# A change to a kernel

A Trainium2 kernel in raw Bass. Each change is traced through the code before it is run; then its result is given, and at the end why.

## The inputs

From the reference program:

~~~python
D_MODEL = 1024
BATCH = 1
SEQ = 256
DEPTH = 2
N_MIXERS = 2
N_ATTN_LAYERS = (DEPTH + 1) // 2
N_RET_LAYERS = DEPTH // 2
NORM_EPS = 1e-6
N_NORMS = 6
D_FF = 2816
DILATED_GROUPS = ((128, 1), (512, 4), (2048, 16))
N_GROUPS = len(DILATED_GROUPS)
H_A = 16
DH_A = 64
D_A = H_A * DH_A
ATTN_IN_COLS = N_GROUPS * 3 * D_A
BLK = 64
NEG_INF = -1e30
NUM_BUCKETS = 32
REL_MAX_DISTANCE = 1024
H_R = 4
DK_R = D_MODEL // H_R
DV_R = 2 * D_MODEL // H_R
D_V = H_R * DV_R
RET_IN_COLS = 2 * H_R * DK_R + 3 * D_V
RET_CHUNK = 128
ROPE_BASE = 10000.0
MEM_LEN = 256
ROPE_THETA = 10000.0
EPS = 1e-6
Q_BLOCK = 128
MAX_POS_OFFSET = 4096
DIFF_HEADS = 8
DIFF_HEAD_DIM = 64
DIFF_V_DIM = 2 * DIFF_HEAD_DIM
DIFF_QK_W = DIFF_HEADS * 2 * DIFF_HEAD_DIM
DIFF_V_W = DIFF_HEADS * DIFF_V_DIM
MLA_HEADS = 8
MLA_Q_LORA = 384
MLA_KV_LORA = 256
MLA_NOPE_DIM = 64
MLA_ROPE_DIM = 32
MLA_V_DIM = 64
MLA_QK_DIM = MLA_NOPE_DIM + MLA_ROPE_DIM
MLA_V_W = MLA_HEADS * MLA_V_DIM
CROSS_HEADS = 4
def setup_inputs(seed=0):
    out = dict(first_inputs(seed))
    for name, value in second_inputs(seed + 1).items():
        if name != "x":
            out[name + "_2"] = value
    return out
def setup_inputs(seed=0):
    import zlib
    import numpy as np
    out = dict(_drawn_inputs(seed))
    spreads = {}
    factors = {'mem_2': 2.929,
     'g_mix_2': 8.0,
     'b_gate_2': 8.0,
     'diff_q_gain_2': 8.0,
     'diff_k_gain_2': 8.0,
     'diff_out_gain_2': 47.954,
     'mla_qa_gain_2': 8.0,
     'mla_kva_gain_2': 8.0,
     'mla_q_gain_2': 8.0,
     'mla_k_gain_2': 8.0,
     'mem_gain_2': 8.0,
     'w_mem_kv_2': 2.776,
     'cross_q_gain_2': 8.0,
     'cross_k_gain_2': 8.0,
     'w_cross_o_2': 2.859,
     'g_mlp_2': 6.009}
    for name, (base, spread) in spreads.items():
        noise = np.random.default_rng([zlib.crc32(name.encode()), seed]).standard_normal(out[name].shape)
        drawn = base * np.exp(spread * noise) if base else spread * noise
        out[name] = __import__('jax').numpy.asarray(drawn.astype(out[name].dtype))
    for name, factor in factors.items():
        out[name] = (out[name] * factor).astype(out[name].dtype)
    return out
~~~

## The kernel

This version passes the check below. Parts that the changes do not touch are left out, as marked.

~~~python
from collections import deque
from dataclasses import dataclass, field
import math
import numpy as np
import concourse.bass as bass
from concourse import mybir
from concourse.alu_op_type import AluOpType as ALU
F32 = mybir.dt.float32
F32R = mybir.dt.float32r
BF16 = mybir.dt.bfloat16
I32 = mybir.dt.int32
ACT = mybir.ActivationFunctionType
AX = mybir.AxisListType
P = 128
# ... lines 15 to 38 left out
CROSS_H, CROSS_D = 4, 128
THETA = 10000.0
LAYERS = 2
BLOCK = 512
TILE = 1024
RAW, SPLIT = 4, 4
SKEW = 4
MEM_TILES = 2 * DC * BLOCK // TILE
REL_W = SEQ + P
# ... lines 48 to 67 left out
        n, step = (SEQ, 1) if g == 0 else (OF_CLASS, CLASSES)
# ... lines 69 to 89 left out
def two_pi_parts():
    parts, rest = [], 2 * math.pi
    for bits in (9, 9, 11):
        step = 2.0 ** (math.floor(math.log2(abs(rest))) - bits + 1)
# ... lines 94 to 103 left out
        self.at, self.count = {}, {}
    def mark(self, sem, *names, by=1):
        n = self.count[id(sem)] = self.count.get(id(sem), 0) + by
        for name in names:
            assert name not in self.at, name
            self.at[name] = (sem, n)
        return sem, by
    def of(self, *name):
        while name not in self.at:
            yield None
        return self.at[name]
# ... lines 115 to 117 left out
    def wait_ge(self, sem, n):
        if self.met.get(id(sem), 0) < n:
            self.met[id(sem)] = n
            self.e.wait_ge(sem, n)
class Ring:
    def __init__(self, ev, items):
        self.ev, self.free, self.held, self.given = ev, deque((item, None) for item in items), {}, {}
# ... lines 125 to 130 left out
    def of(self, *name):
        while name not in self.held:
            yield None
        return self.held[name]
    def give(self, event, *name):
        self.free.append((self.held[name], event))
STEP = "step"
@dataclass
class Transposed:
# ... lines 140 to 143 left out
    def parts(self, half, k):
# ... lines 145 to 154 left out
class Joined:
    some: list
    per: int
    def parts(self, half, k):
# ... lines 159 to 215 left out
class Head:
# ... lines 217 to 232 left out
    raw: object = None
# ... lines 234 to 285 left out
        for _ in range(len(gens)):
# ... lines 287 to 309 left out
        for _ in side:
            pass
    return result
class Kernel:
    def __init__(self, nc, a, stages):
        self.nc, self.a, self.stages = nc, a, stages
        self.ev, self.plan = Events(), []
        self.top = nc.sbuf_base
        psum = nc.alloc_psum_tensor("banks", [P, 8, BLOCK], F32)
        self.banks = Ring(self.ev, [psum[:, b, :] for b in range(8)])
        sem = nc.alloc_semaphore
        self.pe_done, self.act_done = sem("pe_done"), sem("act_done")
        self.dve_done, self.pool_done = sem("dve_done"), sem("pool_done")
        self.w_landed = [sem(f"w_landed{i}") for i in range(RAW)]
        self.w_hi_made, self.w_lo_made, self.w_lo_pool = sem("w_hi_made"), sem("w_lo_made"), sem("w_lo_pool")
# ... lines 325 to 333 left out
        self.raw = [self.sbuf(f"w_raw{i}", [P, TILE]) for i in range(RAW)]
        self.w_hi = [self.sbuf(f"w_hi{i}", [P, TILE], F32R) for i in range(SPLIT)]
        self.w_lo = [self.sbuf(f"w_lo{i}", [P, TILE], F32R) for i in range(SPLIT)]
# ... lines 337 to 341 left out
        at = self.room(2 * DC * SEQ * 4)
# ... lines 343 to 353 left out
        self.causal = self.sbuf("causal", [P, REL_W])
# ... lines 355 to 377 left out
        at = (self.top + 31) // 32 * 32
# ... lines 379 to 387 left out
    def put_t(self, name, kib, chunks):
        at, size = self.big + int(kib * 1024), chunks * SEQ * 4
        assert kib * 1024 + 2 * size <= self.big_bytes, (name, kib)
        hi, lo = (self.nc.alloc_sbuf_tensor_at(f"{name}_{n}", [P, chunks, HALVES, P], F32R, offset=at + m * size) for m, n in enumerate(("hi", "lo")))
        return Transposed(name, hi, lo)
# ... lines 393 to 406 left out
        dst, bank = e.dst[:, f, :], bank[:, 0:SEQ]
# ... lines 408 to 419 left out
    def step(self, *what):
        self.plan.append(what)
# ... lines 422 to 439 left out
    def tile_used(self, i):
        if i == self.hold_at or self.held:
            self.held.append(i + SPLIT)
        else:
            self.split(i + SPLIT)
    def hold_last(self, tiles):
        self.hold_at = len(self.tiles) + tiles - 1
    def release(self, some=SPLIT):
# ... lines 448 to 459 left out
    def block(self, xt, w, rows, c0, n, first=0, skew=False, then=None):
# ... lines 461 to 463 left out
        for k0 in range(0, chunks, per):
            nk = min(per, chunks - k0)
            t = Tile(view[:, k0:k0 + nk, c0:c0 + n], nk, n, b, k0)
# ... lines 467 to 469 left out
                yield from self.tile(t, "mm", then if k0 + per >= chunks else None)
# ... lines 471 to 476 left out
    def pair_of_blocks(self, xt, *of):
        bs = [self.new_block(xt, 0, DC, BLOCK) for _ in of]
        tiles, nk = [], TILE // BLOCK
        for k0 in range(0, DC, nk):
            for b, (w, c0) in zip(bs, of):
                view = w.rearrange("(k p) n -> p k n", p=P)
                tiles.append(Tile(view[:, k0:k0 + nk, c0:c0 + BLOCK], nk, BLOCK, b, k0))
        at, turned, parts, end = len(self.tiles), *self.skewed
        self.skewed = None
        self.tiles += tiles[0:SKEW]
        for n in range(SKEW):
            if n == SKEW - 1:
                turned(1, 0)
                parts()
            self.step("mm", at + n, 0)
            yield
        for n in range(SKEW):
            self.step("mm", at + n, 1)
            yield
            self.split(at + n + SPLIT)
# ... lines 497 to 499 left out
        end()
        for t in tiles[SKEW:]:
            yield from self.tile(t, "mm")
# ... lines 503 to 517 left out
    def whole_blocks(self, xt, *of, paired=False, then=None):
        nk = TILE // SEQ
# ... lines 520 to 522 left out
        for k0 in range(0, DC, nk):
            for b, (w, c0) in zip(bs, of):
                view = w.rearrange("(k p) n -> p k n", p=P)
                yield from self.tile(Tile(view[:, k0:k0 + nk, c0:c0 + SEQ], nk, SEQ, b, k0), "mm_whole", then if k0 + nk == DC else None)
# ... lines 527 to 546 left out
    def project(self, xt, w, rows, n, dst, start=0, after=(), first=0):
        made = [[] for _ in range(HALVES)]
        for c0, m in column_blocks(n):
            def leave(b):
                for half in range(HALVES):
                    self.step("evac", Evac(b, half, self.by_turns(), dst[:, half, c0:c0 + m], list(after)))
                    made[half].append(("evac", b.uid, half))
            yield from self.block(xt, w, rows, start + c0, m, first, then=leave)
        return made
    def pause(self, tiles, polls=16):
        until = len(self.tiles) + tiles
        for _ in range(polls):
# ... lines 559 to 561 left out
    def turn(self, src, dst, half, chunks, after, dst_after=(), flip=False, gain=None):
# ... lines 563 to 566 left out
        dst, bank = z[:, c0:c0 + n, part, :], bank[:, 0:n * P]
        return (dst.rearrange("p k (i c s) -> p s k c i", s=2, c=2)[:, t.half],
                bank.rearrange("p (k c u i) -> p u k c i", k=n, c=2, u=HALVES)[:, part])
    def turn_heads(self, src, dst, heads, after, dst_after=(), gain=None):
# ... lines 571 to 577 left out
    def order(self):
# ... lines 579 to 582 left out
        for i in range(1, RAW):
# ... lines 584 to 586 left out
        for n, (kind, i, j) in enumerate(self.stages):
# ... lines 588 to 598 left out
    def feed_skewed(self):
# ... lines 600 to 610 left out
        def parts():
# ... lines 612 to 614 left out
        def end():
# ... lines 616 to 622 left out
        for n, (kind, i) in enumerate(self.tail):
# ... lines 624 to 633 left out
        self.skewed = turned, parts, end
    def begin(self, st):
        return Transposed(f"x{st}", *self.xt_parts), self.next_gain(), {}
    def feed(self, between=None):
# ... lines 638 to 658 left out
        def all_parts():
            for c in range(2):
                for half in range(HALVES):
                    part(half, c)
            self.second_part = tiles + MEM_TILES - 1, turns
        def second():
            part(0, 1)
            part(1, 1)
            self.release(1)
# ... lines 668 to 673 stand in the diff
            self.tok_after = [[self.feed_turned]] * HALVES
            self.row_means = [self.stat(1) for _ in range(HALVES)]
            for half in range(HALVES):
                self.step("rows", st, half, list(self.x_event[half]), self.stat(2), self.stat(1), self.row_means[half])
        if begun:
            self.second_part = len(self.tiles) + 1, second
            return
        if between:
            tiles = len(self.tiles)
# ... lines 683 to 685 left out
            end()
# ... lines 687 to 690 left out
        if not self.tiles:
            self.held = list(range(SPLIT))
# ... lines 693 to 702 left out
    def last_normed(self, xt, w, rows, factor, turned=None, rows_out=False):
# ... lines 704 to 714 left out
        for c, (c0, m) in enumerate(column_blocks(D)):
# ... lines 716 to 803 left out
    def block_by_parts(self, xt, w, rows, turned):
        view, nk = w.rearrange("(k p) n -> p k n", p=P), TILE // BLOCK
        b = self.new_block(xt, 0, rows // P, BLOCK)
        tiles = [Tile(view[:, k0:k0 + nk, 0:BLOCK], nk, BLOCK, b, k0) for k0 in range(0, rows // P, nk)]
        for n, t in enumerate(tiles):
            if n != 1:
                yield from self.tile(t, "mm")
# ... lines 811 to 819 left out
            self.split(used + SPLIT)
# ... lines 821 to 883 left out
    def attention(self, heads, per_bank, by_whom, done, paired=False, ready=None):
        n = len(heads)
        for place, h in enumerate(heads):
            h.per_bank, h.place = per_bank, place % per_bank
            h.group = (by_whom, heads[place - h.place].uid)
        for i in range(n + 2):
            if i < n:
                if ready:
                    yield from ready(i)
                if heads[i].bias is None:
                    heads[i].raw = self.stat(2)
# ... lines 895 to 917 left out
        for _ in range(4):
# ... lines 919 to 930 left out
    def dilated(self, i, j):
# ... lines 932 to 934 left out
        pairs = [(self.put(f"da_qt{n}", at, [P, DC, SEQ]), self.put(f"da_kt{n}", at + 8, [P, DC, SEQ])) for n, at in enumerate((16, 72))]
# ... lines 936 to 955 left out
        def first_values():
            bs = yield from self.pair_of_blocks(self.xt, (w_in, 2 * D), (w_in, 2 * D + BLOCK))
            for n, b in enumerate(bs):
# ... lines 959 to 993 left out
        def made(g, *c0s):
            return [e for c0 in c0s for kind in ("qt", "kt") for e in got[kind, g, c0]]
        def dense():
# ... lines 997 to 1007 left out
            def turned(n):
                c0 = n * DH_A // SEQ * SEQ
                yield from need(("qt", 0, c0), ("kt", 0, c0))
                heads[n].after = made(0, c0) + got["v", 0, 0] + got["v", 0, BLOCK]
# ... lines 1012 to 1016 left out
        def by_classes(before, g, first):
            c0, quick = first * DH_A, (g, first) == (NG - 1, OCT)
            yield from need(*((kind, g, c1) for kind in ("qt", "kt") for c1 in (c0, c0 + SEQ)))
            at = slice(g * H_A + first, g * H_A + first + OCT)
            o = Oct(self.new(), g, first, *pairs[g % 2], vs[g % 2], nmax[:, at, :], den[:, at, :], self.stat(2 * OCT), made(g, c0, c0 + SEQ), [])
# ... lines 1022 to 1113 left out
        for _ in range(2 * SKEW):
            yield
        for part in range(7):
# ... lines 1117 to 1126 left out
    def retention(self, i, j):
# ... lines 1128 to 1144 left out
        def qkv():
            bs = yield from self.pair_of_blocks(self.xt, (w_in, 0), (w_in, BLOCK))
            got["q"] = [[] for _ in range(HALVES)]
            for c, b in enumerate(bs):
# ... lines 1149 to 1220 left out
    def angles(self):
# ... lines 1222 to 1225 left out
        self.ang, self.turns, self.red = (self.put(n, 49 + 0.5 * m, [P, HALVES, nf]) for m, n in enumerate(("ang", "turns", "reduced")))
        self.step("angles_in", self.x_event[0] + self.x_event[1])
        for _ in range(8):
            yield
        self.step("angles")
        for which in range(2):
# ... lines 1232 to 1249 left out
    def head_norm(self, z, heads, d, after, factor=1.0):
# ... lines 1251 to 1282 left out
        for _ in range(6):
# ... lines 1284 to 1307 left out
    def mix(self, layer, _):
# ... lines 1309 to 1316 left out
        gates = [self.put(f"mx_gate{L}{n}", at, [P, HALVES, D]) for n, at in enumerate((0, 8, 16))]
# ... lines 1318 to 1376 left out
        def merge(n, g, xt, name, rows, first):
# ... lines 1378 to 1381 left out
            view, nk = a[name][layer].rearrange("(k p) n -> p k n", p=P), TILE // BLOCK
            for c, (c0, m) in enumerate(column_blocks(D)):
                b = self.new_block(xt, first, rows // P, m)
                tiles = [Tile(view[:, k0:k0 + nk, c0:c0 + m], nk, m, b, k0) for k0 in range(0, rows // P, nk)]
                for t in tiles[:-1]:
                    yield from self.tile(t, "mm")
# ... lines 1388 to 1398 left out
                self.split(used + SPLIT)
# ... lines 1400 to 1419 left out
        def diff_keys():
            made = []
            for c0, m in column_blocks(D):
                yield from need(("k", c0))
                made += yield from self.leave_normed(got["k", c0], k, c0, DIFF_D)
            turned = []
            for half in range(HALVES):
                turned.append(diff_turned("k", k, half, self.tables[1], made))
                yield
            yield from turn_named("kt", lambda half, c: k[:, half, c * P:(c + 1) * P], kt, DC, turned)
        def memory_keys():
            made = yield from self.leave_normed(got["ck", 0], ck, 0, CROSS_D)
            yield from turn_named("ckt", lambda half, c: ck[:, half, c * P:(c + 1) * P], ckt, CROSS_H, made, [mem_turned])
# ... lines 1433 to 1480 left out
        made = {"cross": [], "mla": [], "diff": []}
        def head(at, **what):
            return Head(self.new(), nmax=nmax[:, at, :], den=den[:, at, :], **what)
        def heads_of(kind):
# ... lines 1485 to 1496 left out
            if kind == "diff":
                for h in range(DIFF_H):
                    for m in range(2):
                        r = slice(m * DIFF_D, (m + 1) * DIFF_D)
# ... lines 1501 to 1504 left out
        def divided(kind, dst, dv, per_bank, first):
            def done(h, h0):
                out = dst[:, :, h0 * dv:(h0 + per_bank) * dv].rearrange("p s (h d) -> p s h d", h=per_bank)
                self.step("divide", h, den[:, first + h0:first + h0 + per_bank, :], out, self.stat(2 * per_bank))
                made[kind].append(("divided", h.uid))
            return done
        def diff_done(h, h0):
            self.step("diff", h, den[:, h0:h0 + 2, :], o_diff[:, h0 // 2, :, :], lam, layer, self.stat(4))
            made["diff"].append(("diffed", h.uid))
# ... lines 1514 to 1518 left out
        def outputs():
# ... lines 1520 to 1526 left out
            for kind, o, c0 in (("cross", o_cross, 4), ("mla", o_mla, 0)):
                for half in range(HALVES):
                    self.turn(lambda h, c, o=o: o[:, 1 - h, c * P:(c + 1) * P], mc_t, half, [(c0 + c, c) for c in range(4)], made[kind], [got["mla", "vals"]])
                turned_out.update((1, c0 + c) for c in range(4))
                yield
        def diff_outputs():
            yield from need(("diff", "vals"))
            for half in range(HALVES):
                z = o_diff[:, :, 1 - half, :]
                t = yield from self.head_norm(z, DIFF_H, 2 * DIFF_D, made["diff"], 1.0 - lam_init)
# ... lines 1537 to 1556 left out
        self.split(used + SPLIT)
        drive(self.last_plain(merged_t, a["w_out_2"][layer], D, turned=merged_turn))
def sp_program(k):
    sp, q, ev = k.nc.sync, Queue(k.nc.sync), k.ev
    for what, *of in k.plan:
# ... lines 1562 to 1566 left out
        if what == "load":
            i, = of
            t = k.tiles[i]
            dst = k.raw[i % RAW][:, 0:t.nk * t.n].rearrange("p (k n) -> p k n", k=t.nk)
            if i >= RAW:
                q.wait_ge(*(yield from ev.of("w_lo", i - RAW)))
            sp.dma_start(dst, t.view).then_inc(*ev.mark(k.w_landed[i % RAW], ("w_raw", i), by=16))
        if what == "split":
            i = of[0] + RAW
            if i < len(k.tiles):
                t = k.tiles[i]
                dst = k.raw[i % RAW][:, 0:t.nk * t.n].rearrange("p (k n) -> p k n", k=t.nk)
                q.wait_ge(*(yield from ev.of("w_lo", i - RAW)))
                sp.dma_start(dst, t.view).then_inc(*ev.mark(k.w_landed[i % RAW], ("w_raw", i), by=16))
        if what == "store":
            half, c, x_event = of
            cols = slice(c * BLOCK, (c + 1) * BLOCK)
            q.wait_ge(*(yield from ev.of(*x_event)))
            q.wait_ge(*(yield from ev.of("masks")))
            sp.dma_start(k.out[0, half * P:(half + 1) * P, cols], k.x[:, half, cols]).then_inc(*ev.mark(k.out_stored, ("out", half, c), by=16))
        yield STEP
    q.wait_ge(*(yield from ev.of("out", HALVES - 1, 1)))
def pe_program(k):
# ... lines 1590 to 1595 stand in the diff
        return bank
    for what, *of in k.plan:
        if what == "setup":
            bank = yield from bank_for("fill", "setup")
            nothing = k.probs.free[0][0]
            q.wait_ge(*(yield from ev.of("fill_ready")))
            for _ in range(4):
                mm = pe.matmul(bank[:, 0:REL_W], nothing[:, 0:P], nothing[:, 0:REL_W], start=True, stop=True)
            mm.then_inc(*ev.mark(k.pe_done, ("filled", "setup")))
            banks.give(ev.at["filled", "setup"], "fill", "setup")
# ... lines 1606 to 1608 left out
        if what == "mm":
            i, *some = of
            t = k.tiles[i]
            b, hi, lo = t.block, k.w_hi[i % SPLIT], k.w_lo[i % SPLIT]
            last = t.k0 + t.nk == b.chunks
            if t.k0 == 0:
                for half in some or range(HALVES):
                    yield from bank_for("blk", b.uid, half)
            q.wait_ge(*(yield from ev.of("w_lo", i)))
            if some:
                half, = some
                bank = banks.held["blk", b.uid, half][:, 0:t.n]
                for j in range(t.nk):
                    c = t.k0 + j
                    q.wait_ge(*(yield from ev.of(*b.xt.event_hi(half, b.first + c))))
                    xh, _ = b.xt.parts(half, b.first + c)
                    pe.matmul(bank, xh, hi[:, j * t.n:(j + 1) * t.n], start=(c == 0), stop=False)
                    pe.matmul(bank, xh, lo[:, j * t.n:(j + 1) * t.n], start=False, stop=False)
                for j in range(t.nk):
                    c = t.k0 + j
                    q.wait_ge(*(yield from ev.of(*b.xt.event(half, b.first + c))))
                    _, xl = b.xt.parts(half, b.first + c)
                    mm = pe.matmul(bank, xl, hi[:, j * t.n:(j + 1) * t.n], start=False, stop=(c == b.chunks - 1))
                over = [("tile", i)] if half == HALVES - 1 else []
                if last or over:
                    mm.then_inc(*ev.mark(k.pe_done, *([("blk", b.uid, half)] if last else []), *over))
            for half in () if some else range(HALVES):
                bank = banks.held["blk", b.uid, half][:, 0:t.n]
                for j in range(t.nk):
                    c = t.k0 + j
                    q.wait_ge(*(yield from ev.of(*b.xt.event(half, b.first + c))))
                    xh, xl = b.xt.parts(half, b.first + c)
                    wh, wl = hi[:, j * t.n:(j + 1) * t.n], lo[:, j * t.n:(j + 1) * t.n]
# ... lines 1642 to 1645 left out
                if last:
                    mm.then_inc(*ev.mark(k.pe_done, ("blk", b.uid, half), *over))
                elif over:
                    mm.then_inc(*ev.mark(k.pe_done, *over))
        if what == "mm_whole":
            i, = of
            t = k.tiles[i]
            b, hi, lo = t.block, k.w_hi[i % SPLIT], k.w_lo[i % SPLIT]
            last = t.k0 + t.nk == b.chunks
            if t.k0 == 0:
# ... lines 1656 to 1662 stand in the diff
                    q.wait_ge(*(yield from ev.of(*b.xt.event(half, c))))
                xh, _ = b.xt.whole(c)
                both = b.xt.whole_pair(c)
                for f in range(2):
                    cols = slice(j * SEQ + f * P, j * SEQ + (f + 1) * P)
                    pair = banks.held["blk", b.uid, f].rearrange("p (m t) -> p m t", m=2)
                    pe.matmul(pair, hi[:, cols], both, start=(c == 0), stop=False)
                    mm = pe.matmul(out[f], lo[:, cols], xh, start=False, stop=(c == DC - 1))
# ... lines 1671 to 1676 stand in the diff
                xh, _ = b.xt.whole(c)
                for f in range(2):
                    cols = slice(j * SEQ + f * P, j * SEQ + (f + 1) * P)
                    pe.matmul(out[f], hi[:, cols], xh, start=(c == 0), stop=False)
                    pe.matmul(out[f], lo[:, cols], xh, start=False, stop=False)
            for j in range(0 if b.paired else t.nk):
                c = t.k0 + j
                for half in range(HALVES):
                    q.wait_ge(*(yield from ev.of(*b.xt.event(half, c))))
                _, xl = b.xt.whole(c)
                for f in range(2):
                    cols = slice(j * SEQ + f * P, j * SEQ + (f + 1) * P)
                    mm = pe.matmul(out[f], hi[:, cols], xl, start=False, stop=(c == DC - 1))
                    if c == DC - 1:
                        mm.then_inc(*ev.mark(k.pe_done, ("blk", b.uid, f), *([("tile", i)] if f else [])))
            if not last:
                mm.then_inc(*ev.mark(k.pe_done, ("tile", i)))
        if what == "row_wide":
            st, _ = of
            bank = yield from bank_for("row_wide", st)
# ... lines 1697 to 1699 left out
            mm.then_inc(*ev.mark(k.pe_done, ("row_wide_mm", st)))
        if what == "mm_chunk":
            i, *some = of
            t = k.tiles[i]
            b, hi, lo = t.block, k.w_hi[i % SPLIT], k.w_lo[i % SPLIT]
            if t.k0 == 0:
                for c in range(2):
                    for half in range(HALVES):
                        yield from bank_for("blk", b.uid, half, c)
            q.wait_ge(*(yield from ev.of("w_lo", i)))
            for c in range(2):
                cols = slice(c * BLOCK, (c + 1) * BLOCK)
                for half in some or range(HALVES):
                    q.wait_ge(*(yield from ev.of(*b.xt.event(half, t.k0))))
                    bank = banks.held["blk", b.uid, half, c]
                    xh, xl = b.xt.parts(half, t.k0)
                    pe.matmul(bank, xh, hi[:, cols], start=(t.k0 == 0), stop=False)
                    pe.matmul(bank, xh, lo[:, cols], start=False, stop=False)
                    mm = pe.matmul(bank, xl, hi[:, cols], start=False, stop=(t.k0 == b.chunks - 1))
                    over = [("tile", i)] if c == 1 and half == HALVES - 1 else []
                    if t.k0 == b.chunks - 1:
                        mm.then_inc(*ev.mark(k.pe_done, ("blk", b.uid, half, c), *over))
                    elif over:
                        mm.then_inc(*ev.mark(k.pe_done, *over))
        if what == "turn":
            t, = of
            order = (k.flip_tokens if t.flip else k.ident)[:, :]
            bank = yield from bank_for("turn", t.uid)
            for e in t.after:
                q.wait_ge(*(yield from ev.of(*e)))
            for j, (c, s) in enumerate(t.chunks):
                mm = pe.transpose(bank[:, j * P:(j + 1) * P], t.src(t.half, s), order)
            mm.then_inc(*ev.mark(k.pe_done, ("turned", t.uid)))
        if what == "turn_heads":
            t, = of
            bank = yield from bank_for("heads", t.uid)
# ... lines 1736 to 1742 left out
            mm.then_inc(*ev.mark(k.pe_done, ("heads_read", t.uid)))
        if what == "scores_pair":
            both = []
            for h in of:
                both.append((yield from bank_for("scores", h.uid)))
                for e in h.after:
                    q.wait_ge(*(yield from ev.of(*e)))
            for s in range(2):
                for h, bank in zip(of, both):
                    mm = pe.matmul(bank[:, s * SEQ:s * SEQ + h.keys(s)], h.q(1 - s), h.k[:, 0:h.keys(s)], start=True, stop=True)
                    if s == 1:
                        mm.then_inc(*ev.mark(k.pe_done, ("scores", h.uid)))
        if what == "scores" and not of[1]:
            h, _ = of
            bank = yield from bank_for("scores", h.uid)
# ... lines 1758 to 1761 left out
            mm.then_inc(*ev.mark(k.pe_done, ("scores", h.uid)))
        if what == "turn_probs":
            h, = of
            bank = yield from bank_for("probs_t", h.uid)
# ... lines 1766 to 1771 left out
            mm.then_inc(*ev.mark(k.pe_done, ("probs_read", h.uid)))
            k.probs.give(ev.at["probs_read", h.uid], "probs", h.uid)
        if what == "values":
            h, = of
            if h.place == 0:
                yield from bank_for("values", *h.group)
# ... lines 1778 to 1785 left out
            mm.then_inc(*ev.mark(k.pe_done, ("vals", h.uid)))
            k.probs_t.give(ev.at["vals", h.uid], "probs_t", h.uid)
        if what == "row_order":
            st, uid = of
            bank = yield from bank_for("row_order", uid)
# ... lines 1791 to 1798 left out
            mm.then_inc(*ev.mark(k.pe_done, ("rows_ordered", uid)))
        if what == "oct_scores":
            o, = of
            both = []
            for b in range(2):
                both.append((yield from bank_for("oct_scores", o.uid, b)))
            for e in o.after:
                q.wait_ge(*(yield from ev.of(*e)))
            for m in range(OCT // 2):
                for s in range(2):
                    for c in range(2):
                        of_class = slice(c * P + s * OF_CLASS, c * P + (s + 1) * OF_CLASS)
                        for b in range(2):
                            rows = slice(b * DH_A, (b + 1) * DH_A)
                            out = both[b][c * OF_CLASS:(c + 1) * OF_CLASS, (2 * m + s) * OF_CLASS:(2 * m + s + 1) * OF_CLASS]
                            mm = pe.matmul(out, o.qt[rows, o.first // 2 + m, of_class], o.kt[rows, o.first // 2 + m, of_class], start=True, stop=True)
            mm.then_inc(*ev.mark(k.pe_done, ("oct_scored", o.uid)))
        if what == "oct_turn":
            o, b = of
            bank = yield from bank_for("oct_turn", o.uid, b)
# ... lines 1819 to 1822 left out
            mm.then_inc(*ev.mark(k.pe_done, ("oct_read", o.uid, b)))
            k.probs.give(ev.at["oct_read", o.uid, b], "oct", o.uid, b)
        if what == "oct_values":
            o, = of
            both = []
            for s in range(2):
                both.append((yield from bank_for("oct_values", o.uid, s)))
# ... lines 1830 to 1834 left out
            for m in range(OCT // 2):
                for b in range(2):
                    h = 2 * m + b
                    for c in range(2):
                        for s in range(2):
                            rows = slice(s * OF_CLASS, (s + 1) * OF_CLASS)
# ... lines 1841 to 1843 left out
            mm.then_inc(*ev.mark(k.pe_done, ("oct_vals", o.uid)))
            for b in range(2):
                k.probs_t.give(ev.at["oct_vals", o.uid], "oct", o.uid, b)
        if what == "bias_rows":
            g, = of
            bank = yield from bank_for("bias_rows", g)
# ... lines 1850 to 1853 left out
            mm.then_inc(*ev.mark(k.pe_done, ("bias_mm", g)))
        if what == "ret_scores":
            h, jh = of
            per = DK_R // P
            bank = yield from bank_for("ret_scores", h, jh)
# ... lines 1859 to 1863 left out
            mm.then_inc(*ev.mark(k.pe_done, ("ret_s", h, jh)))
        if what == "ret_values":
            h, half, direction, _ = of
            bank = yield from bank_for("ret_v", h, half, direction)
# ... lines 1868 to 1870 left out
            for n, jh in enumerate(keys):
# ... lines 1872 to 1874 left out
            mm.then_inc(*ev.mark(k.pe_done, ("ret_v", h, half, direction)))
        if what == "ret_probs_over":
            h, = of
            for jh in range(HALVES):
                k.probs.give(ev.at["ret_v", h, HALVES - 1, 1], "ret", h, jh)
        yield STEP
def act_program(k):
    act, q, ev = k.nc.scalar, Queue(k.nc.scalar), k.ev
    a, banks = k.a, k.banks
    squares = 0
    def give_bank(*name):
        banks.give(ev.at["bank", *name], *name)
    for what, *of in k.plan:
        if what == "setup":
            act.dma_start(k.ident[:, :], a["c_ident"]).then_inc(*ev.mark(k.ident_landed, ("ident",), by=16))
            for c, (sem, name) in enumerate(zip(k.first_gain_landed, ("first_gain", "gain_in"))):
                cols = slice(c * BLOCK, (c + 1) * BLOCK)
                act.dma_start(k.gain_tile[0][:, cols], k.gain_plan[0][cols].partition_broadcast(P)).then_inc(*ev.mark(sem, (name, 0), by=16))
        if what == "split":
            i = of[0]
            m = k.tiles[i].nk * k.tiles[i].n
# ... lines 1896 to 1902 stand in the diff
            q.wait_ge(*(yield from ev.of("blk", e.block.uid, e.half)))
            for w in e.after:
                q.wait_ge(*(yield from ev.of(*w)))
            done = ev.mark(k.act_done, ("evac", e.block.uid, e.half), ("bank", "blk", e.block.uid, e.half))
            if e.block.scale:
                q.wait_ge(*(yield from ev.of(*e.block.scale, e.half)))
                act.activation(e.dst, bank[:, 0:e.block.n], ACT.Copy, scale=k.rows_of(e.block, e.half)).then_inc(*done)
            else:
                act.activation(e.dst, bank[:, 0:e.block.n], ACT.Copy).then_inc(*done)
            give_bank("blk", e.block.uid, e.half)
        if what == "turn":
# ... lines 1914 to 1919 left out
            if t.flip:
                for part in range(2):
                    dst, view = k.turn_views(t, bank, t.dst.hi, part)
                    made = [t.dst.event_hi(part, c) for c, _ in t.chunks] if t.half == HALVES - 1 else []
                    act.activation(dst, view, ACT.Copy).then_inc(*ev.mark(k.act_done, ("turned_hi", t.uid) if part else ("turned_hi_part", t.uid), *made))
            else:
                made = [t.dst.event_hi(t.half, c) for c, _ in t.chunks]
                act.activation(t.dst.hi[:, c0:c0 + n, t.half, :], bank[:, 0:n * P].rearrange("p (c t) -> p c t", c=n), ACT.Copy,
                               scale=1.0 if t.gain is None else t.gain).then_inc(*ev.mark(k.act_done, ("turned_hi", t.uid), *made))
        if what == "in_classes":
# ... lines 1930 to 1933 left out
            view, out = ((z.lo if part else z.hi)[:, k0:k0 + 2, :, :] for z in (src, dst))
            made = [(dst.event if part else dst.event_hi)(half, c) for c in (k0, k0 + 1) for half in range(HALVES)]
            act.activation(out.rearrange("p k h (c j) -> p k (h c) j", c=2), view.rearrange("p k h (i q) -> p k q (h i)", q=CLASSES), ACT.Copy).then_inc(
                *ev.mark(k.act_done, *made))
        if what == "turn_heads":
            t, = of
            if t.by == "act":
# ... lines 1941 to 1945 left out
                act.activation(dst, view, ACT.Copy, scale=1.0 if t.gain is None else t.gain).then_inc(
# ... lines 1947 to 1975 left out
        if what == "row_wide":
# ... lines 1977 to 1979 left out
            if st in k.classes_wide_of:
                act.activation(k.classes_wide_of[st], bank[:, 0:SEQ].rearrange("p (j q) -> p q j", q=CLASSES), ACT.Copy).then_inc(
                    *ev.mark(k.act_done, ("classes_wide", st)))
            act.activation(k.row_wide_of[st][:, 0, :], bank[:, 0:SEQ], ACT.Copy).then_inc(*ev.mark(k.act_done, ("row_wide", st), ("bank", "row_wide", st)))
            give_bank("row_wide", st)
        if what == "hid_join":
# ... lines 1986 to 1989 left out
            for f in range(2):
                bank = yield from banks.of("blk", b.uid, f)
                q.wait_ge(*(yield from ev.of("blk", b.uid, f)))
                act.activation(z[:, f * SEQ:(f + 1) * SEQ], bank[:, SEQ:2 * SEQ], ACT.Copy).then_inc(*ev.mark(k.act_done, ("hid_low", *name, f)))
# ... lines 1994 to 2008 left out
        if what == "hid_split":
# ... lines 2010 to 2013 left out
            made = [ht.event_hi(half, 2 * n + f) for half in range(HALVES) for f in range(2)]
            act.activation(ht.hi[:, 2 * n:2 * n + 2, :, :].rearrange("p c h t -> p (c h t)"), h[:, :], ACT.Copy).then_inc(*ev.mark(k.act_done, ("hid_hi", st, n), *made))
        if what == "scores":
# ... lines 2017 to 2025 left out
            else:
# ... lines 2027 to 2030 left out
                for s in range(2):
                    row = slice(s * SEQ, (s + 1) * SEQ)
# ... lines 2033 to 2035 left out
        if what == "turn_probs" and of[0].by == "act":
# ... lines 2037 to 2043 left out
            act.activation(pt[:, :, :, :].rearrange("p k s t -> p (k s t)")[:, 0:n], bank[:, 0:n], ACT.Copy).then_inc(
                *ev.mark(k.act_done, ("probs_turned", h.uid), ("bank", "probs_t", h.uid)))
            give_bank("probs_t", h.uid)
        if what == "keep" and of[1] == "act":
# ... lines 2048 to 2052 left out
            act.activation(dst, bank.rearrange("p (s c) -> p s c", s=2), ACT.Copy).then_inc(
# ... lines 2054 to 2060 left out
        if what == "oct_turn" and of[0].by[of[1]] == "act":
# ... lines 2062 to 2067 left out
            act.activation(pt[:, :, :, :].rearrange("p k s t -> p (k s t)"), bank, ACT.Copy).then_inc(
                *ev.mark(k.act_done, ("oct_turned", o.uid, b), ("bank", "oct_turn", o.uid, b)))
            give_bank("oct_turn", o.uid, b)
        if what == "oct_keep" and of[2] == "act":
# ... lines 2072 to 2074 left out
            act.activation(dst, bank, ACT.Copy).then_inc(*ev.mark(k.act_done, ("oct_kept", o.uid, s), ("bank", "oct_values", o.uid, s)))
            give_bank("oct_values", o.uid, s)
        if what in ("two_weights", "weights"):
            o, _ = of
            groups = slice(0, 2) if what == "two_weights" else slice(0, NG, NG - 1)
# ... lines 2080 to 2082 left out
        if what == "bias_rows":
# ... lines 2084 to 2087 left out
            act.activation(k.bias_rows[:, at:at + n], bank[0:H_A, 0:n], ACT.Copy, scale=DH_A ** 0.5).then_inc(*ev.mark(k.act_done, ("bias_row", g), ("bank", "bias_rows", g)))
# ... lines 2089 to 2098 left out
        if what == "decay_tile":
# ... lines 2100 to 2104 left out
            act.activation(k.re_decay[n][:, :], span[:, 0:REL_W], ACT.Exp, scale=k.re_small[:, 9, n:n + 1]).then_inc(*ev.mark(k.act_done, ("decay_exps", n)))
            if h == H_R - 1:
                k.tmp.give(ev.at["decay_exps", n], "span", direction)
# ... lines 2108 to 2176 left out
def dve_program(k):
    dve, q, ev = k.nc.vector, Queue(k.nc.vector), k.ev
    a, banks = k.a, k.banks
    def give_bank(*name):
        banks.give(ev.at["bank", *name], *name)
    def rstd_mean(mean, total, count, factor, *name):
        dve.tensor_scalar(mean, total, 1.0 / (count * factor ** 2), EPS / factor ** 2, ALU.mult, ALU.add).then_inc(*ev.mark(k.dve_done, name))
    for what, *of in k.plan:
        if what == "setup":
            dve.memset(k.probs.free[0][0][:, :], 0.0).then_inc(*ev.mark(k.dve_done, ("fill_ready",)))
            dve.memset(k.minus_half[:, :], -0.5).then_inc(*ev.mark(k.dve_done, ("minus_half",)))
# ... lines 2188 to 2196 stand in the diff
            for e in after:
                q.wait_ge(*(yield from ev.of(*e)))
            q.wait_ge(*(yield from ev.of(*("first_gain", 0) if (g, c) == (0, 0) else ("gain_in", g))))
            dve.tensor_tensor(k.tok[:, half, cols], k.x[:, half, cols], k.gain_tile[g % 2][:, cols], ALU.mult).then_inc(
                *ev.mark(k.dve_done, ("gain", st, half, c)))
        if what == "turn":
            t, = of
            n, c0 = len(t.chunks), t.chunks[0][0]
            bank = yield from banks.of("turn", t.uid)
            q.wait_ge(*(yield from ev.of("turned_hi", t.uid)))
            view = bank[:, 0:n * P].rearrange("p (c t) -> p c t", c=n)
            hi, lo = (z[:, c0:c0 + n, t.half, :] for z in (t.dst.hi, t.dst.lo))
            made = [t.dst.event(t.half, c) for c, _ in t.chunks]
            done = ev.mark(k.dve_done, ("bank", "turn", t.uid), *made) if not t.flip else None
            if t.flip:
                for part in range(2):
                    dst, view = k.turn_views(t, bank, t.dst.lo, part)
                    hi_view, _ = k.turn_views(t, bank, t.dst.hi, part)
                    made = [t.dst.event(part, c) for c, _ in t.chunks] if t.half == HALVES - 1 else []
                    names = [("turned_lo", t.uid, part)] if part == 0 else [("bank", "turn", t.uid)]
                    dve.tensor_tensor(dst, view, hi_view.bitcast(F32), ALU.subtract).then_inc(*ev.mark(k.dve_done, *names, *made))
            elif t.gain is None:
                dve.tensor_tensor(lo, view, hi.bitcast(F32), ALU.subtract).then_inc(*done)
            else:
                dve.scalar_tensor_tensor(lo, view, t.gain, hi.bitcast(F32), ALU.mult, ALU.subtract).then_inc(*done)
# ... lines 2222 to 2255 left out
        if what == "out_gain":
            st, half, c, name, g, tok_after = of
            cols = slice(c * BLOCK, (c + 1) * BLOCK)
# ... lines 2259 to 2278 left out
        if what == "update":
            st, half, c, r, x_event = of
            xs, cols = k.x[:, half, c * BLOCK:(c + 1) * BLOCK], slice(c * BLOCK, (c + 1) * BLOCK)
# ... lines 2282 to 2354 left out
        if what == "hid":
# ... lines 2356 to 2362 left out
            elif b.paired:
# ... lines 2364 to 2367 left out
                k.tmp.give(ev.at["hid", st, n, 1], "up", st, n)
# ... lines 2369 to 2375 left out
        if what == "hid_split":
            st, n, ht = of
            h = yield from k.tmp.of("hid", st, n)
            hi, lo = (z[:, 2 * n:2 * n + 2, :, :].rearrange("p c h t -> p (c h t)") for z in (ht.hi, ht.lo))
            made = [ht.event(half, 2 * n + f) for half in range(HALVES) for f in range(2)]
            q.wait_ge(*(yield from ev.of("hid_hi", st, n)))
            dve.tensor_tensor(lo, h[:, :], hi.bitcast(F32), ALU.subtract).then_inc(*ev.mark(k.dve_done, ("hid_lo", st, n), *made))
            k.tmp.give(ev.at["hid_lo", st, n], "hid", st, n)
        if what == "scores":
# ... lines 2385 to 2404 left out
            else:
                raw = h.raw
                q.wait_ge(*(yield from ev.of("scores", h.uid)))
                dve.tensor_reduce(raw, view, AX.X, ALU.max, negate=True).then_inc(*ev.mark(k.dve_done, ("raw_max", h.uid)))
# ... lines 2409 to 2411 left out
                dve.tensor_tensor(h.nmax, raw, h.rows(slice(0, 2)).rearrange("p s o -> p (s o)"), ALU.mult).then_inc(*ev.mark(k.dve_done, ("nmax", h.uid)))
# ... lines 2413 to 2439 left out
        if what == "oct_softmax":
# ... lines 2441 to 2445 left out
            heads = slice(o.first + b, o.first + OCT, 2)
# ... lines 2447 to 2459 left out
            dve.tensor_tensor(of_row(p[:, :]), of_row(p[:, :]), top.rearrange("p (r o) -> p r o", o=1).to_broadcast([P, 2 * n, OF_CLASS]), ALU.subtract).then_inc(
# ... lines 2461 to 2487 left out
        if what in ("two_weights", "weights"):
            o, after = of
            at = slice(o.first, o.first + OCT)
# ... lines 2491 to 2505 left out
            for n, g in enumerate(groups):
                dve.tensor_tensor(coef[:, g, at, :], low, below[n], ALU.subtract).then_inc(
                    *ev.mark(k.dve_done, ("coef_below", o.uid) if n else ("coef_below", o.uid, g)))
            q.wait_ge(*(yield from ev.of("coef_exp", o.uid)))
            for n, g in enumerate(groups):
# ... lines 2511 to 2515 left out
            if not two:
# ... lines 2517 to 2519 left out
                for n, g in enumerate(groups):
                    dve.tensor_tensor(coef[:, g, at, :], coef[:, g, at, :], a, ALU.mult).then_inc(
                        *ev.mark(k.dve_done, ("coefs", o.uid) if n else ("coefs", o.uid, g)))
        if what == "weigh":
            o, part = of
            cols = slice(o.first * DH_A, (o.first + OCT) * DH_A)
# ... lines 2526 to 2536 left out
        if what == "combine":
            o, s = of
            cols = slice(o.first * DH_A, (o.first + OCT) * DH_A)
# ... lines 2540 to 2553 left out
            k.tmp.give(ev.at["combined", o.uid, s], "third", o.uid, s)
# ... lines 2555 to 2589 left out
        if what == "decay_tile":
            direction, h = of
            n = direction * H_R + h
            if h == 0:
# ... lines 2594 to 2597 left out
                dve.tensor_scalar(span[:, 0:REL_W], k.re_dist[:, :], 1.0 if direction == 0 else -1.0, 0.0, ALU.mult, ALU.max).then_inc(
# ... lines 2599 to 2628 left out
        if what == "ret_mul":
# ... lines 2630 to 2635 left out
            k.tmp.give(ev.at["ret_gated", h, half, direction], "ret_n", h, half, direction)
# ... lines 2637 to 2734 left out
        if what == "turning":
# ... lines 2736 to 2755 left out
            dve.tensor_tensor(first, first, one, ALU.subtract).then_inc(*ev.mark(k.dve_done, ("rot_first", t.uid)))
# ... lines 2757 to 2766 left out
        if what == "lambda":
# ... lines 2768 to 2777 left out
            dve.tensor_tensor(lam[:, 4:5], lam[:, 2:3], lam[:, 3:4], ALU.subtract).then_inc(*ev.mark(k.dve_done, ("lam_diff", layer)))
# ... lines 2779 to 2822 left out
        if what == "diff":
# ... lines 2824 to 2842 left out
            dve.tensor_tensor(out, tv[:, :, 0, :], tv[:, :, 1, :], ALU.subtract).then_inc(*ev.mark(k.dve_done, ("diffed", h.uid)))
# ... lines 2844 to 2864 left out
def pool_program(k):
    pool, q, ev = k.nc.gpsimd, Queue(k.nc.gpsimd), k.ev
# ... lines 2867 to 2870 left out
    for what, *of in k.plan:
# ... lines 2872 to 2880 left out
        if what == "split" and of[1] == "pool":
            i = of[0]
            m = k.tiles[i].nk * k.tiles[i].n
            q.wait_ge(*(yield from ev.of("w_hi", i)))
            hi, lo, raw = k.w_hi[i % SPLIT][:, 0:m], k.w_lo[i % SPLIT][:, 0:m], k.raw[i % RAW][:, 0:m]
            pool.tensor_tensor(lo, raw, hi.bitcast(F32), ALU.subtract).then_inc(*ev.mark(k.w_lo_pool, ("w_lo", i)))
# ... lines 2887 to 2995 left out
    for _ in engines[0]:
# ... lines 2997 to 3016 left out
~~~

## The check

Each version is built for the chip and then run in the instruction-level simulator with its race detector on. The run must end, and the outputs must be finite and agree with the reference within bounds. A version can fail by a data race, a semaphore race, a deadlock, NaN or inf, wrong values, a read of memory that it has not written, or a refusal by the build. The simulator fills memory that was never written with NaN and refuses most reads of bytes that still belong to an earlier tile.

## Change 1, to the kernel above

~~~diff
--- before.py
+++ after.py
@@ -668,6 +668,7 @@
             turns()
             end()
         def end():
+            self.step("warm", 3)
             self.release()
             self.pending = None
             self.step("next_gain", g + 2, list(gained.values()))
@@ -1590,6 +1591,13 @@
     pe, q, ev = k.nc.tensor, Queue(k.nc.tensor), k.ev
     banks = k.banks
     def bank_for(*name):
+        if what == "warm":
+            n, = of
+            bank = yield from bank_for("fill", "warm")
+            for _ in range(n):
+                mm = pe.matmul(bank[:, 0:REL_W], nothing[:, 0:P], nothing[:, 0:REL_W], start=True, stop=True)
+            mm.then_inc(*ev.mark(k.pe_done, ("filled", "warm")))
+            banks.give(ev.at["filled", "warm"], "fill", "warm")
         bank, given = yield from banks.take(*name)
         if given:
             q.wait_ge(*given)
@@ -1656,7 +1664,7 @@
                 for f in range(2):
                     yield from bank_for("blk", b.uid, f)
             out = [banks.held["blk", b.uid, f][:, 0:SEQ] for f in range(2)]
-            q.wait_ge(*(yield from ev.of("w_lo", i)))
+            q.wait_ge(*(yield from ev.of("w_lo_part" if i == 0 else "w_lo", i)))
             for j in range(t.nk if b.paired else 0):
                 c = t.k0 + j
                 for half in range(HALVES):
@@ -1671,6 +1679,8 @@
                     if c == DC - 1:
                         mm.then_inc(*ev.mark(k.pe_done, ("blk", b.uid, f), *([("tile", i)] if f else [])))
             for j in range(0 if b.paired else t.nk):
+                if 2 * j == t.nk:
+                    q.wait_ge(*(yield from ev.of("w_lo", i)))
                 c = t.k0 + j
                 for half in range(HALVES):
                     q.wait_ge(*(yield from ev.of(*b.xt.event_hi(half, c))))
@@ -1896,7 +1906,10 @@
             q.wait_ge(*(yield from ev.of("w_raw", i)))
             if i >= SPLIT:
                 q.wait_ge(*(yield from ev.of("tile", i - SPLIT)))
-            act.activation(k.w_hi[i % SPLIT][:, 0:m], k.raw[i % RAW][:, 0:m], ACT.Copy).then_inc(*ev.mark(k.w_hi_made, ("w_hi", i)))
+            parts = [slice(0, m // 2), slice(m // 2, m)] if i == 0 else [slice(0, m)]
+            for n, part in enumerate(parts):
+                made = ("w_hi", i) if n == len(parts) - 1 else ("w_hi_part", i)
+                act.activation(k.w_hi[i % SPLIT][:, part], k.raw[i % RAW][:, part], ACT.Copy).then_inc(*ev.mark(k.w_hi_made, made))
         if what == "evac" and of[0].by == "act":
             e, = of
             bank = yield from banks.of("blk", e.block.uid, e.half)
@@ -2188,9 +2201,12 @@
         if what == "split" and of[1] == "dve":
             i = of[0]
             m = k.tiles[i].nk * k.tiles[i].n
-            q.wait_ge(*(yield from ev.of("w_hi", i)))
-            hi, lo, raw = k.w_hi[i % SPLIT][:, 0:m], k.w_lo[i % SPLIT][:, 0:m], k.raw[i % RAW][:, 0:m]
-            dve.tensor_tensor(lo, raw, hi.bitcast(F32), ALU.subtract).then_inc(*ev.mark(k.w_lo_made, ("w_lo", i)))
+            parts = [slice(0, m // 2), slice(m // 2, m)] if i == 0 else [slice(0, m)]
+            for n, part in enumerate(parts):
+                end = n == len(parts) - 1
+                q.wait_ge(*(yield from ev.of("w_hi" if end else "w_hi_part", i)))
+                hi, lo, raw = k.w_hi[i % SPLIT][:, part], k.w_lo[i % SPLIT][:, part], k.raw[i % RAW][:, part]
+                dve.tensor_tensor(lo, raw, hi.bitcast(F32), ALU.subtract).then_inc(*ev.mark(k.w_lo_made, ("w_lo" if end else "w_lo_part", i)))
         if what == "gain" and of[3] == "dve":
             st, half, c, _, g, after = of
             cols = slice(c * BLOCK, (c + 1) * BLOCK)
~~~

### Trace

1. The diff, hunk by hunk.
 a. `end()` inside `feed` appends the plan step `("warm", 3)` before `self.release()`.
 b. Inside the PE helper `bank_for`, above `banks.take`, a branch `if what == "warm"` is added, with fill matmuls, a mark on `pe_done` and a bank give.
 c. In `mm_whole`, the first weight wait becomes `w_lo_part` for tile 0.
 d. In the unpaired first loop of `mm_whole`, a wait on `w_lo` is added at `2 * j == t.nk`.
 e. ACT makes `w_hi` of tile 0 in two halves; `w_hi_made` counts one more.
 f. The DVE split makes `w_lo` of tile 0 in two halves; `w_lo_made` counts one more.

2. Hunk a. `step` does only `self.plan.append(what)`. The engine programs walk the plan with separate `if what == ...` tests and, in the printed PE and SP loops, reach `yield STEP` for any name. An unknown name therefore issues nothing. Tile numbers come from `self.tiles`, which `step` does not touch, so `held` and `release` keep their tiles.

3. Hunk b. Does the warm branch ever run? It sits in the body of `bank_for`, not in the plan loop. `bank_for` is a generator whose body runs only when some branch calls it. For the current step to be "warm", the PE loop would need a branch for "warm" that calls `bank_for`. The printed branches ("setup", "mm", "mm_whole", "turn" and so on) each test another name. While any of them runs, `what` holds that other name, so the inserted test is false and control falls through to `banks.take` as before.

4. If it did run, `bank_for("fill", "warm")` would enter itself with `what` still "warm" and recurse without end. A second stage would also repeat the mark name against `assert name not in self.at`. Both need a caller, and no printed line is one. Short pieces of the PE loop are left out, such as lines 1606 to 1608, and are not guessed at. Scoping: `what`, `of` and `nothing` are locals of `pe_program` read by closure, while `n`, `mm` and the inner `bank` are local to `bank_for`. The helper assigned `bank` before, so no outer name is captured differently. The warm-up matmuls are simply never emitted, which costs nothing in values.

5. Hunk e, ACT, tile 0. For a whole-block tile `nk = TILE // SEQ = 4`, `n = 256`, `m = 1024`. Parts are 0:512 and 512:1024. `enumerate` gives n=0 the name `("w_hi_part", 0)` and n=1 the name `("w_hi", 0)`; with the first increment from zero these are counts 1 and 2. Tile 1 has one part, name `("w_hi", 1)`, count 3. Tile 4 waits for tile 0's release and then makes one part. Every count comes from `Events.mark`, so later waits shift consistently. The raw wait `("w_raw", 0)` precedes both halves and covers the full load, since its DMA increments by 16 on one semaphore and the marked value is the full 16.

6. Hunk f, DVE. Part 0 waits for `w_hi_part`, that is `w_hi_made >= 1`, reads raw and hi 0:512, and writes lo 0:512. Part 1 waits for `w_hi_made >= 2` and does 512:1024. Can ACT's second write collide with DVE's first read? The columns differ: ACT writes 512:1024 of hi while DVE reads 0:512. Could count 1 be met by another increment? Only ACT increments `w_hi_made`, and the Trainium skill's page on PSUM states that ScalarE and VectorE queues are strict FIFO, so the first half's increment is the one that reaches 1. The operands are SBUF to SBUF, F32 and F32R bitcast as before, at even, element-aligned starts.

7. Hunks c and d, PE, tile 0 unpaired. It waits for `w_lo_part`, `w_lo_made >= 1`. At j=0 and f=1, cols are 128:256; at j=1 and f=1, cols are 384:512. All lie in the first half. At j=2, `2 * 2 == 4` holds and PE waits for `w_lo` of tile 0, count 2, before cols 512:640; j=3 ends at 1024. The second loop over `xl` comes after that wait and reads all of hi safely. DVE's `w_lo_part` follows its wait on `w_hi_part`, so hi 0:512 is written too. For other tiles the j=2 wait repeats the one just met, and `Queue.wait_ge` drops it.

8. Would a paired tile 0 miss the second wait? The paired loop has none, so columns from 512 could then be read while DVE writes them. The choice is an argument, `paired=False` by default, and the call sites are left out. A tile 0 used through "mm" would wait for the full `w_lo` and be untouched. No printed line makes tile 0 paired.

9. Could Pool split tile 0? Pool marks only `("w_lo", i)`, and `mm_whole` would wait for a missing `w_lo_part` until the build stalls. The lines choosing the engine in `split` are left out. Nothing printed gives tile 0 to Pool; this remains an open risk.

10. Raw slot reuse. The SP load of tile 4 waits for `("w_lo", 0)`, now the second DVE half. Count 2 follows the first half in FIFO order, so both halves of raw slot 0 have been read. ACT's reads precede the DVE halves through `w_hi_part` and `w_hi`. The overwrite of `w_hi[0]` and `w_lo[0]` by tile 4 still needs `("tile", 0)`, marked by a matmul after the second wait. That closes the reuse.

11. Weighing. The misplaced warm code looks wrong but is unreachable from the printed lines, so it changes no instruction. The riskiest new access is PE reading tile 0's second half, closed by the wait at `2 * j == t.nk`. The paired and Pool cases rest on unseen lines. The forecast is that the version will pass, with the warm-up having no effect.

Verdict before the run: it passes the check (chance of passing: 84 in 100).

### Result

The version passed the check. It also gave the right result on a Trainium2 chip.

## Why change 1 passed

A near version failed with a data race:

~~~text
RaceCondition: Single-core race (core 0)
READ(w_hi0_53) without proper synchronization with prior op WRITE(w_hi0_53) which is Activation instruction #7, but this READ is only synchronized with Activation instructions through #6.
Prior Instruction I-320 : ACT Activation out=[dt.float32r@w_hi0_53_set+512:[[1024, 128], [1, 512]]] in=[dt.float32@w_raw0_49_set+512:[[1024, 128], [1, 512]], 0, 1, 0] func=ActivationFunctionType.Copy  update:S[w_hi_made]++1
[cut]
~~~

From that version to this one:

~~~diff
--- before.py
+++ after.py
@@ -1667,6 +1667,4 @@
             q.wait_ge(*(yield from ev.of("w_lo_part" if i == 0 else "w_lo", i)))
             for j in range(t.nk if b.paired else 0):
-                if 2 * j == t.nk:
-                    q.wait_ge(*(yield from ev.of("w_lo", i)))
                 c = t.k0 + j
                 for half in range(HALVES):
@@ -1682,4 +1680,6 @@
                         mm.then_inc(*ev.mark(k.pe_done, ("blk", b.uid, f), *([("tile", i)] if f else [])))
             for j in range(0 if b.paired else t.nk):
+                if 2 * j == t.nk:
+                    q.wait_ge(*(yield from ev.of("w_lo", i)))
                 c = t.k0 + j
                 for half in range(HALVES):
~~~

The weakest place is tile 0 in `mm_whole`. PE starts once `w_lo_part` is met, which covers only columns 0:512 of `w_hi` and `w_lo`. With four chunks of 256 columns, j=0 and j=1 stay below 512. At j=2, `if 2 * j == t.nk:` makes PE wait for `("w_lo", i)` before it reads 512:640. DVE raises that event only after waiting for `("w_hi", 0)`, so both second halves are written. The rule comes from the code: each half may be read only after the event that covers it.

The near version had the same two lines in the paired loop, `for j in range(t.nk if b.paired else 0)`. For an unpaired block that loop makes no trips, so the wait was never issued. Its message names the write of `w_hi0` at `+512`, 512 columns long, as Activation instruction #7, and a READ synchronized only through #6. #6 is likely the first-half copy, reached through `w_hi_part` and `w_lo_part`. The reader is not named in the printed text; it is likely the PE matmul on `hi[:, cols]` at j=2. Moving the wait into the unpaired loop closes this.

The warm branch sits inside `bank_for`, and no printed caller runs with `what == "warm"`, so it likely emits nothing.

The trace in hindsight. Step 7 decided it: it ran j=0 to j=3 and found the wait at j=2, before columns 512:640. Step 8 asked whether tile 0 could be paired, and step 9 whether Pool could split it; both rested on left-out lines. The near version's race answers step 8, since a wait in the paired loop did not protect the second half. The pass answers step 9, because `w_lo_part` is marked only in the printed DVE split, and a missing mark would have stopped the build. The inert warm branch of steps 3 and 4 agrees with the pass, though part of the PE loop is not printed.

To carry over. When a producer is split into halves and the consumer's first wait is lowered to the first half, check that the second wait stands in the loop that the split tile really executes, before the first column of the second half.
